# A change to a kernel

A Trainium2 kernel in raw Bass. Each change is traced through the code before it is run; then its result is given, and at the end why.

## The inputs

From the reference program:

~~~python
D_MODEL = 1024
BATCH = 1
SEQ = 512
DEPTH = 1
HEAD_DIM = 64
NSA_HEADS = 8
NSA_KV = 2
SWA_HEADS = 8
SWA_KV = 1
CMP_STRIDE = 16
CMP_LEN = 2 * CMP_STRIDE
CMP_HIDDEN = 256
SEL_LEN = 64
SEL_TOPN = 16
SEL_LOCAL = 2
NSA_WINDOW = 512
SWA_WINDOW = 128
Q_BLOCK = 128
D_FF = 2816
ROPE_THETA = 10000.0
RMS_EPS = 1e-6
FFN_HALF = 0.5
NEG_INF = -1e30
FORCE = 1e9
NSA_Q_W = NSA_HEADS * HEAD_DIM
NSA_KV_W = NSA_KV * HEAD_DIM
NSA_GATE_W = 3 * NSA_HEADS
SWA_Q_W = SWA_HEADS * HEAD_DIM
SWA_KV_W = SWA_KV * HEAD_DIM
IN_WIDTHS = (NSA_Q_W, NSA_KV_W, NSA_KV_W, NSA_KV_W, NSA_KV_W, NSA_KV_W, NSA_KV_W, NSA_GATE_W,
             SWA_Q_W, SWA_KV_W, SWA_KV_W, D_MODEL, D_MODEL)
DEPTH_2 = 2
DN_HEADS = 4
DN_DK = 128
DN_DV = 128
DN_QK = DN_HEADS * DN_DK
DN_V = DN_HEADS * DN_DV
DN_CONV = 5
CHUNK = 64
N_DIR = 2
CF_WIDTH = 512
CF_CONV = 31
N_BRANCH = 2
EPS = 1e-6
D_IN = sum(SIZES)
_drawn_inputs = setup_inputs
def setup_inputs(seed=0):
    out = dict(first_inputs(seed))
    for name, value in second_inputs(seed + 1).items():
        if name != "x":
            out[name + "_2"] = value
    return out
def setup_inputs(seed=0):
    import zlib
    import numpy as np
    out = dict(_drawn_inputs(seed))
    spreads = {}
    factors = {'norm_ffn1': 5.194,
     'norm_mix': 8.0,
     'cmp_pe_k': 8.0,
     'cmp_pe_v': 11.509,
     'swa_sinks': 41.733,
     'norm_ffn2': 6.222,
     'cf_conv_b_2': 5.419,
     'cf_ln_w_2': 3.728,
     'cf_ln_b_2': 8.0,
     'gate_b_2': 8.0,
     'dn_norm_w_2': 3.007}
    for name, (base, spread) in spreads.items():
        noise = np.random.default_rng([zlib.crc32(name.encode()), seed]).standard_normal(out[name].shape)
        drawn = base * np.exp(spread * noise) if base else spread * noise
        out[name] = jnp.asarray(drawn.astype(out[name].dtype))
    for name, factor in factors.items():
        out[name] = (out[name] * factor).astype(out[name].dtype)
    return out
~~~

## The kernel

This version passes the check below. Parts that the changes do not touch are left out, as marked.

~~~python
from collections import namedtuple
import numpy as np
import concourse.bass as bass
from concourse import mybir
F32 = mybir.dt.float32
F32R = mybir.dt.float32r
I32 = mybir.dt.int32
U8 = mybir.dt.uint8
ALU = mybir.AluOpType
ACT = mybir.ActivationFunctionType
AX = mybir.AxisListType
P = 128
S = 512
NT = S // P
D = 1024
KD = D // P
# ... lines 17 to 44 left out
_at = 0
for _name, _n in (("norm_ffn1", 8), ("norm_mix", 8), ("norm_ffn2", 8), ("norm_final", 8), ("final2", 8),
                  ("sinks", 8), ("pe_k", 16), ("pe_v", 16), ("inv_freq", 1)):
    COLS[_name] = (_at, _n)
    _at += _n
N_COLS = _at
LCOLS = {}
_at = 0
for _name, _n in (("norm", 8), ("qkv_w", 12 * QKV_TAPS), ("cf_w", 4 * CF_TAPS), ("cf_b", 4), ("ln_w", 4),
                  ("ln_b", 4), ("gate_b", 16), ("dn_w", 1), ("a_log", 8), ("dt_bias", 8)):
    LCOLS[_name] = (_at, _n)
    _at += _n
N_LCOLS = _at
MATS = ["ident", "ones", "rot", "tri_f", "tri_b", "quad", "spot"]
BASE = 32
# ... lines 60 to 65 stand in the diff
    "whi": (82048, [P, RING, UNIT], F32R),
    "wlo": (65664, [P, RING, UNIT], F32R),
    "cols": (114816, [P, N_COLS], F32),
    "mats": (115200, [P, len(MATS), P], F32),
    "lcols": (118784, [P, N_LAYER, N_LCOLS], F32),
    "rt": (120704, [P, 4, S], F32),
    "wfin": (115168, [P, 8], F32),
    "epsc": (128896, [P, 16], F32),
    "scl": (128960, [P, 8 * NT], F32),
    "wab": (129088, [P, N_LAYER, KD * 16], F32),
    "levels": (130112, [P, 2, len(LEVELS), P], U8),
    "small": (131904, [P, 10, NT, 8], F32),
    "rn": (106624, [P, S], F32),
    "rn1": (108672, [P, S], F32),
    "cosR": (110720, [P, S], F32),
    "sinR": (112768, [P, S], F32),
    "ups": (98432, [P, 2, S], F32),
    "mid": (133248, [P, NF, S], F32),
    "sil": (178304, [P, 2, S], F32),
    "mh": (182400, [P, 2, S], F32R),
# ... lines 86 to 125 left out
    "qkv": (141952, [P, 12, S], F32),
# ... lines 127 to 138 left out
    "blk_w": (195200, [P, 32, BASE], F32),
    "pick": (207488, [P, 32, BASE], F32),
    "kk": (215680, [P, 16, BASE], F32),
    "pick_b": (219776, [P, 16, BASE], F32),
    "outer": (221824, [P, 256], F32),
    "z_o": (158336, [P, 4, S], F32),
    "z_cu": (215680, [P, 4, S], F32),
    "fh": (141952, [P, 8, S], F32R),
    "fl": (199296, [P, 8, S], F32R),
}
Memory = namedtuple("Memory", [*PLACES, "ps"])
SIGNALS = (
    "wlo nl_even nl_odd unit xl xh whi eps len_sum len_root spread in_par total sums norm_row rn g_scaled "
    "u_scaled ml down rope vtok xr rot vxr vturn blk z1 in_mix cmp1 hidden kc2 cmp2 kc_raw kc_rot kcc "
# ... lines 153 to 160 stand in the diff
Signals = namedtuple("Signals", SIGNALS.split())
def col(m, name, i=0, n=1):
    return m.cols[:, COLS[name][0] + i:COLS[name][0] + i + n]
def lcl(m, l, name, i=0, n=1):
    return m.lcols[:, l, LCOLS[name][0] + i:LCOLS[name][0] + i + n]
def mat(m, name):
    return m.mats[:, MATS.index(name), :]
def heads4(row):
    return row.unsqueeze(2).broadcast_to([P, DN_H, P])
def all_heads(t):
    return t.unsqueeze(1).broadcast_to([P, DN_H, P])
def per_head(t):
    return t.rearrange("p (h c) -> p h c", h=DN_H)
DeltaBuffers = namedtuple("DeltaBuffers", "AT St Y rest vn T vt DT qd kdec U")
def delta_buffers(m, d):
    at, st = (per_head(m.rt[:, 2 * d + r, :]) for r in range(2))
    y, t, dt, qd, kdec, u = (per_head(m.dl[:, d, n, :]) for n in range(6))
# ... lines 178 to 190 left out
def mid_parts(m, i):
    return (m.mh_last[:], m.ml_last[:]) if i == NF - 1 else (m.mh[:, i % 2, :], m.ml[:, i % 2, :])
# ... lines 193 to 204 left out
def after_base(n, l, at):
    return n * (l + 1) + at + 1
# ... lines 207 to 232 left out
POINTS = ["decay", "level1", "join1", "level2", "join2", "last", "keys", "values", "out"]
Z_BANKS = (6, 7, 4)
POINT_TILES = {"decay": 3, "level1": 2, "join1": 1, "level2": 2, "join2": 1, "last": 1, "keys": 2, "values": 2, "out": 2}
SHARED_POINTS = ("level1", "join1", "level2", "join2", "values")
POINT_TAPS = {"decay": 1, "level1": 0, "level2": 1, "last": 1, "keys": 7, "out": 4}
LEAD_UNITS = 8
# ... lines 239 to 243 left out
def delta_slots():
    slots, unit, t = {}, LEAD_UNITS, 0
    places = [(i, point) for i in range(NT) for point in POINTS]
# ... lines 247 to 276 left out
def tensor_engine(pe, m, s):
    ps = m.ps
# ... lines 279 to 350 left out
    def token_sums(e):
        rows = [m.rt[:, 3, :]] if e == 3 else [m.rt[:, 3, :], square_row(m, 6, KD - 1)]
        pe.wait_ge(s.total, TOTALS[e] - (len(rows) - 1))
        for r, row in enumerate(rows):
            if r:
                keep_busy(2)
                pe.wait_ge(s.square, 8 * 7)
# ... lines 358 to 482 left out
    def attention(call):
# ... lines 484 to 489 left out
        def gates(slot):
            for n, t0, t1 in GATE_SLOTS[call][slot]:
# ... lines 492 to 496 left out
                for t in range(t0, t1):
                    ins = multiply(u0 + n, t, ps[:, 4, :], m.xh[:, t, :], m.xl[:, t, :], t == 0, t == KD - 1)
                if t1 == KD:
# ... lines 500 to 588 left out
    def merge(g):
# ... lines 590 to 609 left out
        for c in range(KD):
            pe.wait_ge(s.wlo, u0 + c + 1)
            if g == 1 and c == 2:
                pe.wait_ge(s.root, 5)
# ... lines 614 to 620 left out
    def layer(l):
# ... lines 622 to 642 left out
        def keys_by_keys(out, t):
            ts = slice(t * P, (t + 1) * P)
            for n in range(DN_H):
                ins = pe.matmul(out[:, n * P:(n + 1) * P], m.qkv[:, 4 + n, ts], m.qkv[:, 4 + n, ts], start=True,
                                stop=True)
            return ins
        for j in range(12):
# ... lines 650 to 666 left out
            if j == 8:
# ... lines 668 to 675 left out
                ins.then_inc(s.d_kk)
            if j == 10:
                pe.wait_ge(s.kk_read, 2 * l + 1)
                keys_by_keys(ps[:, 5, :], 3).then_inc(s.d_kk)
# ... lines 680 to 685 left out
        for n in range(LEAD_UNITS):
# ... lines 687 to 721 left out
    def gate_tiles(l, n, t0, t1):
# ... lines 723 to 727 left out
        for t in range(t0, t1):
            ins = multiply(u, t, ps[:, 6 + n % 2, :], m.xh[:, t, :], m.xl[:, t, :], t == 0, t == KD - 1)
        if t1 == KD:
            ins.then_inc(s.unit)
    def heads(f):
        for n in range(DN_H):
            ins = f(n, slice(n * P, (n + 1) * P))
        return ins
    def chunk(l, i):
        return [(d, 8 * l + 2 * i + d, banks(m, d), delta_buffers(m, d),
                 slice(i * P, (i + 1) * P) if d == 0 else slice((NT - 1 - i) * P, (NT - i) * P),
                 i if d == 0 else NT - 1 - i) for d in range(2)]
    def first_products(l, i):
        for d, at, X, b, ts, t in chunk(l, i):
            tri = mat(m, "tri_f" if d == 0 else "tri_b")
            g = m.small[:, 8, t, 4 * d:4 * d + 4]
            if i:
                pe.wait_ge(s.d_snew, at - 1)
# ... lines 746 to 753 stand in the diff
        for n in range(DN_H):
            for h in range(2):
                ins = pe.matmul(out[half(h), half(h, n)], lhsT[half(h), n, half(h)], rhs[half(h), n, half(h)], start=True,
                                stop=True)
        return ins
    def quarter_products(both):
        for n in range(DN_H):
            for out, lhsT, rhs, r, c in both:
                ins = pe.matmul(out[half(c), half(1 - c, n)], lhsT[half(r), n, half(c)], rhs[half(r), n, half(1 - c)],
                                start=True, stop=True)
        return ins
    def delta(l):
        nl = len(LEVELS)
        def fill(i, point):
            for n, t0, t1 in DELTA_SLOTS[i, point]:
                gate_tiles(l, n, t0, t1)
        for i in range(NT):
# ... lines 771 to 775 left out
            for d, at, X, b, ts, t in both:
# ... lines 777 to 779 left out
                heads(lambda n, hs: pe.transpose(X[2][:, hs], b.T[:, n, :], ident)).then_inc(s.d_u)
            if i:
                fill(i, "decay")
            for lv in range(1, nl):
                for d, at, X, b, ts, t in both:
                    if lv > 1:
                        pe.wait_ge(s.d_att, at + 1)
                        pe.wait_ge(s.d_t, level_event(nl, at, lv))
                        heads(lambda n, hs: pe.transpose(X[1][:, hs], b.T[:, n, :], ident)).then_inc(s.d_u)
                        pe.wait_ge(s.d_ys, level_event(nl - 1, at, lv - 1))
                    else:
                        pe.wait_ge(s.d_qd, at + 1)
                        pe.wait_ge(s.d_at, at + 1)
                    if lv == 1:
                        half_products(X[0], b.AT, b.T).then_inc(s.d_y)
                    if lv == 1:
                        heads(lambda n, hs: pe.matmul(X[1][:, hs], m.qkv[:, 4 + n, ts], m.qkv[:, n, ts], start=True,
                                                      stop=True)).then_inc(s.d_qk)
                if lv > 1:
                    quarter_products([(X[0], b.AT, b.T, d, 1 - d) for d, at, X, b, ts, t in both]).then_inc(s.d_y, 2)
                fill(i, f"level{lv}")
                for d, at, X, b, ts, t in both:
                    pe.wait_ge(s.d_us, level_event(nl, at, lv))
                    pe.wait_ge(s.d_ys, level_event(nl - 1, at, lv))
                    if lv == 1:
                        half_products(X[2], b.U, b.Y).then_inc(s.d_uy)
                if lv > 1:
                    quarter_products([(X[2], b.U, b.Y, 1 - d, 1 - d) for d, at, X, b, ts, t in both]).then_inc(s.d_uy, 2)
                fill(i, f"join{lv}")
            for d, at, X, b, ts, t in both:
                heads(lambda n, hs: pe.transpose(X[0][:, hs], m.qkv[:, 4 + n, ts], ident)).then_inc(s.d_ttk)
            for d, at, X, b, ts, t in both:
                pe.wait_ge(s.d_t, level_event(nl, at, nl))
                heads(lambda n, hs: pe.transpose(X[1][:, hs], b.T[:, n, :], ident)).then_inc(s.d_u)
                heads(lambda n, hs: pe.transpose(X[2][:, hs], m.qkv[:, 8 + n, ts], ident)).then_inc(s.d_ttv)
            fill(i, "last")
            for d, at, X, b, ts, t in both:
                pe.wait_ge(s.d_kd, at + 1)
                if i == 0:
                    pe.wait_ge(s.d_s0, 2 * l + d + 1)
                heads(lambda n, hs: pe.matmul(X[0][:, hs], m.qkv[:, 4 + n, ts], b.St[:, n, :], start=True,
                                              stop=True)).then_inc(s.d_ks)
            fill(i, "keys")
            for d, at, X, b, ts, t in both:
                pe.wait_ge(s.d_us, level_event(nl, at, nl))
                pe.wait_ge(s.d_rest, at + 1)
                heads(lambda n, hs: pe.matmul(X[1][:, hs], b.U[:, n, :], b.rest[:, n, :], start=True,
                                              stop=True)).then_inc(s.d_vn)
            fill(i, "values")
            for d, at, X, b, ts, t in both:
                pe.wait_ge(s.d_vns, at + 1)
                heads(lambda n, hs: pe.matmul(X[0][:, hs], b.kdec[:, n, :], b.vn[:, n, :], start=True,
                                              stop=True)).then_inc(s.d_s)
                pe.wait_ge(s.d_q, at + 1)
                for n in range(DN_H):
                    out = X[2][:, n * P:(n + 1) * P]
                    pe.matmul(out, b.St[:, n, :], b.qd[:, n, :], start=True, stop=False)
                    ins = pe.matmul(out, b.vn[:, n, :], b.DT[:, n, :], start=False, stop=True)
                ins.then_inc(s.d_o)
            fill(i, "out")
    warm_up()
    ffn(0)
    mixer_projections()
    for call in range(4):
        attention(call)
    merge(0)
    ffn(1)
    for l in range(N_LAYER):
        layer(l)
        merge(1 + l)
    keep_busy(3)
# ... lines 851 to 857 stand in the diff
    def step(ins):
        nonlocal steps
        ins.then_inc(s.act_step)
        steps += 1
        return steps
    def then(ins):
        act.wait_ge(s.act_step, step(ins))
    def weights_upto(u):
        nonlocal split
        while split < min(u, N_UNITS):
            slot = split % RING
            act.wait_ge((s.raw0, s.raw1, s.raw2, s.raw3)[slot], 16 * (split // RING + 1))
            act.copy(m.whi[:, slot, :], m.raw[:, slot, :]).then_inc(s.whi)
            split += 1
    def x_high(e, k):
# ... lines 873 to 879 stand in the diff
            act.activation(hi[:, k, :], m.h[:, k, :], ACT.Copy, scale=x_gain(m, e)(k)).then_inc(s.xh)
    def square(e, k):
        n = TOTALS[e] - 7 + k
        if k >= 6 and e in (1, 3):
            act.wait_ge(s.total, n - 5)
        elif k >= 3 and e not in (1, 3):
            act.wait_ge(s.total, n - 2)
        if k == 0 and e:
            act.wait_ge(s.sums, e)
        scale = m.wfin[:, k:k + 1] if e == 3 else 1.0
        act.activation(square_row(m, e, k), m.h[:, k, :], ACT.Square, scale=scale).then_inc(s.square)
    def root(e):
        if e == 3:
            act.preload_act_table_set("sqrt_and_others")
        act.wait_ge(s.sums, e + 1)
        out, of = (token_norms(m), ps[:, 6, 0:NT] if e == 3 else ps[:, 0:NT, 0]) if e in BY_TOKEN else (m.rn1[:] if e == 4 else m.rn[:], ps[:, 6, :])
        act.activation(out, of, ACT.Sqrt, bias=m.epsc[:, 9:10] if e == 3 else eps, scale=1.0 / D).then_inc(s.root)
    def norm_rows(e):
        act.wait_ge(s.norm_row, 1 if e == 3 else 3)
        act.copy(m.rn[:], ps[:, 6 if e == 3 else 5, :]).then_inc(s.rn)
    def ffn(f):
# ... lines 901 to 903 left out
        root(e)
# ... lines 905 to 908 left out
        for i in range(NF):
            weights_upto(u0 + 2 * i + AHEAD + 1)
            act.wait_ge(s.g_scaled, NF * f + i + 1)
            act.activation(m.sil[:, i % 2, :], m.sil[:, i % 2, :], ACT.Silu).then_inc(s.sil)
            weights_upto(u0 + 2 * i + AHEAD + 2)
            if i == NF - 2:
                for n in range(2):
                    act.wait_ge(s.mid, NF * f + n + 1)
                    act.copy(mid_parts(m, n)[0], m.mid[:, n, :]).then_inc(s.mh)
            if f == 0 and i in (3, 4):
                act.wait_ge(s.angle, i - 2)
                act.activation((m.sinT, m.cosT)[i - 3][:], m.ang[:, (3, 0)[i - 3], :], ACT.Sin).then_inc(s.trig)
        def middle(i):
            if 2 <= i < NF - 1:
                act.wait_ge(s.unit, u0 + 2 * NF + i - 1)
            act.wait_ge(s.mid, NF * f + i + 1)
            act.copy(mid_parts(m, i)[0], m.mid[:, i, :]).then_inc(s.mh)
# ... lines 926 to 936 left out
        for k in range(KD + 2):
            if k < KD:
                x_high(e + 1, k)
            if k >= 2:
                square(e + 1, k - 2)
    def mixer_projections():
        u0 = U0_MIX
        def features(w):
# ... lines 945 to 948 left out
            act.copy(m.hid[:, :, 0:62], turned).then_inc(s.z1)
        def hidden(w):
            x1, x2, x3 = (m.hidt[0:62, r, :] for r in range(3))
            act.wait_ge(s.cmp1, 2 * w + 1)
            act.copy(x1, ps[0:62, 7, 0:2 * P]).then_inc(s.z1)
            act.wait_ge(s.poly, w + 1)
            act.activation(x3, x2, ACT.Tanh, scale=float(np.sqrt(2 / np.pi))).then_inc(s.tanh)
        weights_upto(u0 + 3 + AHEAD)
        root(1)
        for u in range(2, 16):
            weights_upto(u0 + u + AHEAD + 1)
            if u in ROPE_AT:
# ... lines 961 to 965 left out
                act.copy(m.xr[:, u % 2, :], ps[:, u % 4, :]).then_inc(s.xr)
            if u - 1 in TURN_AT:
# ... lines 968 to 970 left out
                act.copy(m.vtok[:, :, n, :] if n < 2 else m.vsw[:], turned).then_inc(s.vtok)
# ... lines 972 to 975 left out
            if u == 8:
                act.wait_ge(s.cmp2, 1)
                act.copy(m.hid2[:, 0, 0:62], ps[:, 6, 0:62]).then_inc(s.kc_raw)
            if u == 10:
                hidden(1)
            if u == 11:
                act.wait_ge(s.vtok, 3)
                act.activation(m.gts[:], m.vsw[:, :, HD:HD + 24], ACT.Sigmoid).then_inc(s.gts_sig)
            if u == 12:
                features(1)
            if u == 13:
                act.wait_ge(s.vc_raw, 1)
                for g in range(2):
                    ins = act.copy(m.vcc[0:31, g, :], ps[0:31, 6, 128 + 64 * g:128 + 64 * g + HD])
                ins.then_inc(s.vcc)
    def attention(call):
# ... lines 992 to 995 left out
        def exponents(n):
# ... lines 997 to 1003 left out
            act.wait_ge(s.negmax, at + 1)
# ... lines 1005 to 1010 left out
        def evacuate(n):
# ... lines 1012 to 1018 left out
            act.copy(m.pt[:, n % 2, 0, 0:w], ps[:, 5, 0:w]).then_inc(s.pt0)
        def gates(slot):
            for n, t0, t1 in GATE_SLOTS[call][slot]:
                if t0 == 0:
                    weights_upto(u0 + n + AHEAD + 1)
                if t1 == KD:
# ... lines 1025 to 1029 left out
                    act.copy(m.gates[:, 4 * call + n, :], ps[:, 4, :]).then_inc(s.gate_row)
        def compressed_turn(pair):
            act.wait_ge(s.cturn, 2 * call + pair + 1)
            for hh in range(2):
                act.copy(m.ptc[0:31, hh, :], ps[0:31, 5 + hh, :]).then_inc(s.ptc)
        if nsa:
            act.wait_ge(s.csub, call + 1)
            e = m.ce[:].rearrange("p c h i n -> p (c h i) n")[:, :, 0:CMP_N]
            act.activation(e, e, ACT.Exp, scale=SCALE).then_inc(s.cexp)
# ... lines 1039 to 1043 left out
        for n in range(turns):
# ... lines 1045 to 1049 left out
            if call == 3 and n == turns // 2:
                act.wait_ge(s.o_new, 2)
                for k in range(2):
                    act.copy(m.mx_h[:, k, :], m.qall[:, k, :]).then_inc(s.mix_hi)
            if n in (turns // 2 - 1, turns - 1) and not (call == 3 and n == turns - 1):
                act.wait_ge(s.pv, first + n + 1)
                act.copy(m.qall[:, 2 * call + pair, :], ps[:, 7, :]).then_inc(s.o_new)
# ... lines 1057 to 1059 left out
    def merge(g):
        mixer = g == 0
        u0 = U0_MIX + 32 if mixer else U0_LAYER[g - 1] + L_OUT
        if mixer:
            act.wait_ge(s.o_new, 7)
            act.wait_ge(s.unit, u0)
            for k in range(2, KD):
                if k == 5:
                    act.copy(m.gates[:, 15, :], ps[:, 4, :]).then_inc(s.gate_row)
                    act.wait_ge(s.pv, A_FIRST[4])
                    act.copy(m.qall[:, 7, :], ps[:, 7, :]).then_inc(s.o_new)
                if k == 7:
                    act.wait_ge(s.o_new, 8)
                act.copy(m.xh[:, k, :], m.qall[:, k, :]).then_inc(s.mix_hi)
        y = m.m1_y if mixer else m.m2_y
        for c in range(KD):
            p = c % 2
            weights_upto(u0 + c + AHEAD + 1)
            if mixer:
                if c >= 2:
                    act.wait_ge(s.ysum, c - 1)
                act.wait_ge(s.gate_scaled, 2 * c + 2)
                for r in range(2):
                    act.activation(m.m1_sg[:, p, r, :], m.gates[:, 2 * c + r, :], ACT.Sigmoid).then_inc(s.sg)
            if g == 1 and c == 6:
                root(4)
            act.wait_ge(s.ysum, 8 * g + c + 1)
            act.copy(y[:, 2 * c, :], m.rt[:, p, :]).then_inc(s.yh)
            if g == 1 and c < 4:
                square(4, 2 * c)
                square(4, 2 * c + 1)
        u0 += 8
        e = (2, 5, 6)[g]
        for c in range(KD):
            if c:
                x_high(e, c - 1)
                square(e, c - 1)
            weights_upto(u0 + c + AHEAD + 1)
        if g == 2:
            act.preload_act_table_set("sqrt_and_others")
        x_high(e, KD - 1)
        square(e, KD - 1)
    def shared_tap(l, k):
        src, w = m.up[:, 3, k:k + S], lcl(m, l, "cf_w", CF_TAPS * 3 + k)
        if k == 0:
            act.activation(m.cu[:, 3, :], src, ACT.Identity, bias=lcl(m, l, "cf_b", 3), scale=w).then_inc(s.prod)
        else:
# ... lines 1107 to 1109 left out
    def gate_unit(l, n):
        u = gate_unit_at(l, n)
        act.wait_ge(s.unit, u + 1)
        bias = lcl(m, l, "gate_b", 8 * (n % 2) + n // 2)
        act.activation(m.sg[:, n, :], ps[:, 6 + n % 2, :], ACT.Sigmoid, bias=bias).then_inc(s.filled)
    def layer(l):
        u0 = U0_LAYER[l]
        weights_upto(u0 + AHEAD + 2)
        root((3, 5)[l])
        if l == 0:
            norm_rows(3)
            act.preload_act_table_set("sigmoid_and_others")
        for c in range(4):
            weights_upto(u0 + 2 * c + AHEAD + 1)
            act.wait_ge(s.g_scaled, 2 * NF + 4 * l + c + 1)
            act.activation(m.acc[:, c % 2, :], m.acc[:, c % 2, :], ACT.Sigmoid).then_inc(s.glu_sig)
            weights_upto(u0 + 2 * c + AHEAD + 3)
            for k in range(4 * c, 4 * c + 4) if c < 2 else ():
                act.wait_ge(s.y, 8 * l + k + 1)
# ... lines 1129 to 1134 stand in the diff
        act.wait_ge(s.zero, l + 1)
        def qkv_silu(j):
            act.wait_ge(s.qconv, 12 * l + j + 1)
            act.activation(m.qkv[:, QKV_ORDER[j], :], m.acc[:, j % 2, :], ACT.Silu).then_inc(s.qkv)
            if j < 8:
                act.wait_ge(s.qkv, 12 * l + j + 1)
                sq = m.rt[:, j, :] if j < 4 else m.sqq[:, j - 4, :]
                act.activation(sq, m.qkv[:, QKV_ORDER[j], :], ACT.Square).then_inc(s.sq_qkv)
        def inverse_lengths(count, bank, scale):
            act.wait_ge(s.len_sum, count)
            then(act.activation(ps[:, bank, :], ps[:, bank, :], ACT.Ln, bias=eps, scale=scale))
            act.activation(m.roots[:], ps[:, bank, :], ACT.Exp, scale=-0.5).then_inc(s.len_root)
        def diagonal_blocks(t, bank):
            for q in range(P // BASE):
                rows = slice(q * BASE, (q + 1) * BASE)
                ins = act.copy(m.kk[rows, 4 * t:4 * t + 4, :], per_head(ps[rows, bank, :])[:, :, rows])
            return ins
        for j in range(12):
# ... lines 1153 to 1158 left out
                act.wait_ge(s.ab_t, l + 1)
                ab = ps[:, 4, 0:16 * NT].rearrange("p (t n) -> p t n", t=NT)
                act.activation(m.small[:, 9], ab[:, :, 8:16], ACT.Sigmoid)
                act.activation(m.small[:, 7, 0, :], lcl(m, l, "a_log", 0, 8), ACT.Exp).then_inc(s.decay)
            if j == 3:
                act.wait_ge(s.soft_dve, 2 * l + 1)
                act.activation(m.small[:, 2], m.small[:, 1], ACT.Exp, scale=-1.0).then_inc(s.soft_act)
            if j == 5:
                act.wait_ge(s.soft_dve, 2 * l + 2)
                act.activation(m.small[:, 5], m.small[:, 3], ACT.Ln).then_inc(s.soft_act)
            if j < POOL_TAPS_QKV:
                shared_tap(l, j)
            if j == 9:
                act.wait_ge(s.cum, l + 1)
# ... lines 1173 to 1187 stand in the diff
            if n == 0:
                inverse_lengths(3 * l + 2, 0, 1.0)
                act.wait_ge(s.cum_s, 3 * l + 1)
                act.activation(m.dsm[:, 2], m.dsm[:, 0], ACT.Exp).then_inc(s.cum_s)
                act.activation(m.dsm[:, 3], m.dsm[:, 1], ACT.Exp)
                act.wait_ge(s.cum_d, 2 * l + 1)
                act.activation(m.dsm[:, 4], m.dsm[:, 4], ACT.Exp).then_inc(s.cum_s)
            if n == FIRST_PRODUCTS:
                decays(l, 0)
            gate_unit(l, n)
        delta(l)
        def z_unit(n):
            u = u0 + L_Z + n
            weights_upto(u + AHEAD + 1)
            act.wait_ge(s.unit, u + 1)
            z = m.z_o if n < 4 else m.z_cu
            act.activation(z[:, n % 4, :] if n < 7 else ps[:, Z_BANKS[1], :], ps[:, Z_BANKS[n % 3], :], ACT.Silu).then_inc(s.filled)
        def split_rows(k):
            src = m.o[:, k, :] if k < 4 else m.cu[:, k - 4, :]
            act.wait_ge(s.z_used, 8 * l + k + 1)
            act.copy(m.fh[:, k, :], src).then_inc(s.mix_hi)
        weights_upto(u0 + L_Z + AHEAD + 1)
        act.wait_ge(s.d_onew, 8 * l + 8)
        act.wait_ge(s.d_snew, 8 * l + 8)
# ... lines 1212 to 1217 stand in the diff
        z_unit(3)
        weights_upto(u0 + L_Z + 4 + AHEAD + 1)
        for c in range(4):
            act.wait_ge(s.cu_c, 4 * l + c + 1)
            act.activation(m.rt[:, c, :], m.cu[:, c, :], ACT.Square).then_inc(s.cu_sq)
        z_unit(4)
        z_unit(5)
        for k in range(4):
            split_rows(k)
        weights_upto(u0 + L_Z + 6 + AHEAD + 1)
        act.wait_ge(s.var, l + 1)
        then(act.activation(ps[:, 5, :], ps[:, 5, :], ACT.Ln, bias=eps, scale=1.0 / (4 * P)))
        act.activation(ps[:, 5, :], ps[:, 5, :], ACT.Exp, scale=-0.5).then_inc(s.root_cu)
        z_unit(6)
# ... lines 1232 to 1240 left out
        act.copy(m.fh[:, 7, :], ps[:, Z_BANKS[1], :]).then_inc(s.mix_hi)
        weights_upto(u0 + L_OUT + AHEAD + 1)
    def decays(l, i):
        if i == 0:
            act.wait_ge(s.cum_d, 2 * l + 2)
        for d, at, X, b, t in chunk(l, i):
            cum = m.dsm[:, 0, t, 4 * d:4 * d + 4]
            act.wait_ge(s.d_pre, after_base(1, l, at))
            if i:
                act.wait_ge(s.d_o, at - 1)
            for n in range(DN_H):
                ins = act.activation(b.DT[:, n, :], X[0][:, n, :], ACT.Relu, bias=cum[:, n:n + 1], scale=-1.0)
            then(ins)
            act.activation(b.DT, b.DT, ACT.Exp, scale=-1.0).then_inc(s.d_dec)
            act.activation(b.qd, X[0], ACT.Exp).then_inc(s.d_qd)
    def chunk(l, i):
        return [(d, 8 * l + 2 * i + d, [per_head(x) for x in banks(m, d)], delta_buffers(m, d),
                 i if d == 0 else NT - 1 - i) for d in range(2)]
    def delta(l):
        nl = len(LEVELS)
        pooled = POOL_TAPS_QKV
        def fill(i, point):
            nonlocal pooled
# ... lines 1264 to 1271 stand in the diff
        act.wait_ge(s.cum_s, 3 * l + 3)
# ... lines 1273 to 1278 stand in the diff
                for d, at, X, b, t in both:
                    act.wait_ge(s.d_y, level_event(nl - 1, at, lv))
                    act.copy(b.Y, X[0]).then_inc(s.d_ys)
                fill(i, f"level{lv}")
                fill(i, f"join{lv}")
            for d, at, X, b, t in both:
                ekd = m.dsm[:, 4, t, 4 * d:4 * d + 4]
                act.wait_ge(s.d_ttk, at + 1)
                for n in range(DN_H):
                    ins = act.activation(b.kdec[:, n, :], X[0][:, n, :], ACT.Copy, scale=ekd[:, n:n + 1])
                ins.then_inc(s.d_kd)
            for d, at, X, b, t in both:
                act.wait_ge(s.d_ttv, at + 1)
                act.copy(b.vt, X[2]).then_inc(s.d_vt)
            fill(i, "last")
            fill(i, "keys")
            for d, at, X, b, t in both:
                act.wait_ge(s.d_vn, at + 1)
                act.copy(b.vn, X[1]).then_inc(s.d_vns)
            fill(i, "values")
            for d, at, X, b, t in both:
                et = m.dsm[:, 3, t, 4 * d:4 * d + 4]
                act.wait_ge(s.d_o, at + 1)
# ... lines 1302 to 1311 left out
    for k in range(KD):
        square(0, k)
# ... lines 1314 to 1325 left out
    root(6)
    norm_rows(6)
def vector_engine(dve, m, s):
    ps = m.ps
# ... lines 1330 to 1344 left out
    def add_square(e, k):
        n = TOTALS[e] - 7 + k
        dve.wait_ge(s.square, 8 * e + k + 1)
# ... lines 1348 to 1350 left out
    def inverse(e):
        rn = token_norms(m) if e in BY_TOKEN else m.rn1[:] if e == 4 else m.rn[:]
        dve.wait_ge(s.root, e + 1)
# ... lines 1354 to 1361 left out
    def rope_table(n):
# ... lines 1363 to 1379 left out
        dve.tensor_scalar(r, r, -float(np.float32(np.pi)), None, ALU.max).then_inc(s.angle)
    def ffn(f):
# ... lines 1382 to 1384 left out
        def middle(i):
            hi, lo = mid_parts(m, i)
            dve.wait_ge(s.mh, NF * f + i + 1)
            dve.tensor_tensor(lo, m.mid[:, i, :], hi.bitcast(F32), ALU.subtract).then_inc(s.ml)
        for i in range(NF):
            p = i % 2
            dve.wait_ge(s.unit, u0 + 2 * i + 1)
            if i >= 2:
                dve.wait_ge(s.mid, NF * f + i - 1)
            dve.tensor_tensor(m.sil[:, p, :], ps[:, 2 * p, :], m.rn[:], ALU.mult).then_inc(s.g_scaled)
            dve.wait_ge(s.unit, u0 + 2 * i + 2)
            dve.tensor_tensor(m.ups[:, p, :], ps[:, 2 * p + 1, :], m.rn[:], ALU.mult).then_inc(s.u_scaled)
            dve.wait_ge(s.sil, NF * f + i + 1)
            dve.wait_ge(s.u_scaled, NF * f + i + 1)
            dve.tensor_tensor(m.mid[:, i, :], m.sil[:, p, :], m.ups[:, p, :], ALU.mult).then_inc(s.mid)
# ... lines 1400 to 1417 left out
    def mixer_projections():
        u0 = U0_MIX
        dve.wait_ge(s.trig, 2)
# ... lines 1421 to 1463 left out
        def hidden(w):
# ... lines 1465 to 1468 left out
            dve.tensor_tensor(x2, x2, x1, ALU.mult).then_inc(s.poly)
            dve.wait_ge(s.tanh, w + 1)
            then(dve.tensor_scalar(x3, x3, 0.5, 0.5, ALU.mult, ALU.add))
            dve.tensor_tensor(x1, x3, x1, ALU.mult).then_inc(s.hidden)
        for u in range(2, 16):
# ... lines 1474 to 1493 left out
            if u == 12:
                dve.wait_ge(s.gts_sig, 1)
# ... lines 1496 to 1499 left out
    def attention(call):
# ... lines 1501 to 1506 left out
        def exponents(n):
# ... lines 1508 to 1520 left out
            if nsa:
                dve.tensor_scalar(nm, mx, -SCALE, None, ALU.mult).then_inc(s.negmax)
            else:
# ... lines 1524 to 1526 left out
                dve.tensor_tensor(m.st[:, p, 4, 2:4], sinks, mx, ALU.subtract).then_inc(s.negmax)
# ... lines 1528 to 1544 left out
        if nsa:
# ... lines 1546 to 1556 left out
            dve.tensor_tensor(e, e, wide(0), ALU.subtract).then_inc(s.csub)
            dve.wait_ge(s.cexp, call + 1)
# ... lines 1559 to 1587 left out
    def mixer_low(k):
        hi, lo = mixer_parts(m, k)
        dve.wait_ge(s.mix_hi, k + 1)
        dve.tensor_tensor(lo, m.qall[:, k, :], hi.bitcast(F32), ALU.subtract).then_inc(s.mix_lo)
    def merge(g):
# ... lines 1593 to 1605 left out
            sg = [m.m1_sg[:, p, r, :] if mixer else m.sg[:, 2 * c + r, :] for r in range(2)]
            for r in range(2):
                t = step(dve.tensor_tensor(sg[r], sg[r], ps[:, bank + r, :], ALU.mult))
            settle(t)
            y = m.rt[:, p, :]
            dve.tensor_tensor(y, sg[0], sg[1], ALU.add).then_inc(s.ysum)
            dve.wait_ge(s.yh, 8 * g + c + 1)
            dve.tensor_tensor(out[:, 2 * c + 1, :], y, out[:, 2 * c, :].bitcast(F32), ALU.subtract).then_inc(s.yl)
            for k in (2 * c, 2 * c + 1) if g == 1 and c < 4 else ():
                if k:
                    add_square(4, k)
            if g == 1 and c == 6:
                inverse(4)
        u0 += 8
# ... lines 1620 to 1625 stand in the diff
        for c in range(KD):
            dve.wait_ge(s.unit, u0 + c + 1)
            if g == 1:
                dve.wait_ge(s.h_scaled, c + 1)
            dve.tensor_tensor(m.h[:, c, :], m.h[:, c, :], ps[:, 4 + c % 4, :], ALU.add).then_inc(s.h_new)
            if c:
                if g < 2:
                    x_low(e, c - 1)
                if c > 1:
                    add_square(e, c - 1)
            if g == 1 and c < KD - 1:
                scale_h(c + 1)
        if g < 2:
            x_low(e, KD - 1)
            add_square(e, KD - 1)
    def layer(l):
# ... lines 1642 to 1710 left out
        def unit_length(n, bank):
            tile = QKV_ORDER[n]
            dve.wait_ge(s.spread, 3 * l + 1 + n // 4)
            dve.scalar_tensor_tensor(out=m.qkv[:, tile, :], in0=m.qkv[:, tile, :], scalar=P ** -0.5 if tile < 4 else 1.0,
# ... lines 1715 to 1719 left out
        def pick_rows():
# ... lines 1721 to 1725 left out
            for d in range(2):
                dve.memset(delta_buffers(m, d).St, 0.0).then_inc(s.d_s0)
# ... lines 1728 to 1732 left out
        def block_matrices():
# ... lines 1734 to 1736 left out
            dve.wait_ge(s.kk_read, 2 * l + 2)
# ... lines 1738 to 1754 left out
        for j in range(12):
# ... lines 1756 to 1760 left out
            if j >= 2:
                dve.wait_ge(s.qkv, 12 * l + j - 1)
# ... lines 1763 to 1811 left out
        def low_part(n):
            src = m.o[:, n, :] if n < 4 else m.cu[:, n - 4, :]
            dve.wait_ge(s.mix_hi, 8 * l + 8 + n + 1)
# ... lines 1815 to 1828 left out
        for n in range(4, 7):
            times_z(n)
            if n > 4:
                low_part(n - 1)
        low_part(6)
        last = ps[:, Z_BANKS[1], :]
        dve.wait_ge(s.filled, 24 * l + GATE_UNITS + 8)
        dve.wait_ge(s.cu_silu, 4 * l + 4)
        dve.tensor_tensor(last, m.cu[:, 3, :], last, ALU.mult).then_inc(s.z_used)
        dve.wait_ge(s.mix_hi, 8 * l + 16)
        dve.wait_ge(s.z_used, 8 * l + 8)
        dve.tensor_tensor(m.fl[:, 7, :], last, m.fh[:, 7, :].bitcast(F32), ALU.subtract).then_inc(s.mix_lo)
    def chunk(l, i):
        return [(d, 8 * l + 2 * i + d, [per_head(x) for x in banks(m, d)], delta_buffers(m, d),
                 i if d == 0 else NT - 1 - i) for d in range(2)]
# ... lines 1844 to 1851 stand in the diff
            dve.wait_ge(s.d_qk, at + 1)
            dve.tensor_tensor(b.DT, X[1], b.DT, ALU.mult).then_inc(s.d_att)
    def triangles(l, i):
        for d, at, X, b, t in chunk(l, i):
            tri = mat(m, "tri_f" if d == 0 else "tri_b")
            dve.wait_ge(s.d_att, at + 1)
            dve.tensor_tensor(b.DT, b.DT, all_heads(tri), ALU.mult)
    def start_inverse(l, i, d):
        d, at, X, b, t = chunk(l, i)[d]
        at_block = 16 * d + 4 * t
        w = m.blk_w[:, at_block:at_block + 4, :].unsqueeze(2).broadcast_to([P, DN_H, P // BASE, BASE])
        mask = m.levels[:, d, 0, :].rearrange("p (q c) -> p q c", c=BASE).unsqueeze(1)
        dve.wait_ge(s.d_t0, at + 1)
        dve.copy_predicated(b.T.rearrange("p h (q c) -> p h q c", c=BASE),
                            mask.broadcast_to([P, DN_H, P // BASE, BASE]), w).then_inc(s.d_t)
    def delta(l, cf_tap):
        nl = len(LEVELS)
        taps = list(DELTA_TAPS)
        def conv(point):
            n = POINT_TAPS[point]
# ... lines 1872 to 1874 left out
        for i in range(NT):
# ... lines 1876 to 1880 left out
            for lv in range(1, nl + 1):
                for d, at, X, b, t in both:
                    be = m.small[:, 9, t, 4 * d:4 * d + 4]
                    dve.wait_ge(s.d_u, level_event(nl, at, lv))
                    dve.tensor_tensor(b.U, X[2 if lv == 1 else 1], heads4(be), ALU.mult).then_inc(s.d_us)
# ... lines 1886 to 1892 left out
                if lv < nl:
                    for d, at, X, b, t in both:
                        dve.wait_ge(s.d_uy, level_event(nl - 1, at, lv))
# ... lines 1896 to 1898 left out
            for d, at, X, b, t in both:
                eg = m.dsm[:, 2, t, 4 * d:4 * d + 4]
                dve.wait_ge(s.d_ks, at + 1)
# ... lines 1902 to 1905 left out
                ins.then_inc(s.d_rest)
            conv("keys")
            for d, at, X, b, t in both:
                o = m.o[:, :, t * P:(t + 1) * P]
                dve.wait_ge(s.d_o, at + 1)
# ... lines 1911 to 1916 left out
                dve.wait_ge(s.d_s, at + 1)
# ... lines 1918 to 1946 left out
def pool_engine(pool, m, s):
# ... lines 1948 to 1977 left out
    def delta(l):
        pooled = POOL_TAPS_QKV
        def fill(i, point):
            for n, t0, t1 in DELTA_SLOTS[i, point]:
                if t0 == 0:
                    weights_upto(U0_LAYER[l] + L_GATE + n + AHEAD + 1)
        for i in range(NT):
            both = [(d, 8 * l + 2 * i + d, delta_buffers(m, d), i if d == 0 else NT - 1 - i) for d in range(2)]
            for d, at, b, t in both:
                if i:
                    pool.wait_ge(s.d_vn, at - 1)
                else:
                    pool.wait_ge(s.qkv, 12 * l + 12)
                    pool.wait_ge(s.l2, 8 * l + 8)
                pool.tensor_copy(b.T, all_heads(mat(m, "ident"))).then_inc(s.d_t0)
            for d, at, b, t in both:
                pool.wait_ge(s.d_qd, at + 1)
                pool.tensor_tensor(b.qd, b.qd, m.qkv[:, 0:4, t * P:(t + 1) * P], ALU.mult).then_inc(s.d_q)
            for point in POINTS:
                fill(i, point)
                if point in SHARED_POINTS and pooled < CF_TAPS:
# ... lines 1999 to 2007 left out
    for l in range(N_LAYER):
# ... lines 2009 to 2020 left out
        weights_upto(u0 + L_GATE + LEAD_UNITS + AHEAD)
# ... lines 2022 to 2027 left out
def sync_engine(sp, m, s, a):
    raw = (s.raw0, s.raw1, s.raw2, s.raw3)
    for u in range(N_UNITS):
        slot = u % RING
        if u == 2 * RING:
            sp.dma_start(m.ang[:, 0, :].bitcast(I32), a["pos"]).then_inc(s.in_par, 16)
        if u == 4 * RING:
            sp.dma_start(m.msk[:], a["masks"]).then_inc(s.in_mix, 16)
            sp.dma_start(m.w2k[:], a["w2k"]).then_inc(s.in_mix, 16)
            sp.dma_start(m.w2v[:], a["w2v"]).then_inc(s.in_mix, 16)
            sp.dma_start(m.wab[:], a["wab"].rearrange("l p k n -> p l (k n)")).then_inc(s.in_mix, 16)
            sp.dma_start(m.levels[:], a["levels"]).then_inc(s.in_mix, 16)
        if u == 6 * RING:
            sp.dma_start(m.w1k[:], a["w1"][0]).then_inc(s.in_mix, 16)
        if u == U0_MIX + 4:
# ... lines 2043 to 2049 stand in the diff
            sp.wait_ge(s.unit, u - RING + 1)
        sp.dma_start(m.raw[:, slot, :], a["stream"][u]).then_inc(raw[slot], 16)
    for k in range(6):
        sp.wait_ge(s.h_out, k + 1)
        sp.dma_start(a["outT"][:, k:k + 1, :], m.h[:, k:k + 1, :]).then_inc(s.out_dma, 16)
    sp.wait_ge(s.out_dma, 16 * KD)
def scalar_stores(act, m, s, a):
    for n, k in enumerate((6, 7)):
        act.wait_ge(s.h_end, n + 1)
        act.dma_start(a["outT"][:, k:k + 1, :], m.h[:, k:k + 1, :]).then_inc(s.out_dma, 16)
# ... lines 2060 to 2066 stand in the diff
    places = [nc.alloc_sbuf_tensor_at(name, shape, dtype, offset=at) for name, (at, shape, dtype) in PLACES.items()]
    m = Memory(*places, nc.alloc_psum_tensor("ps", [P, 8, S], F32))
    s = Signals(*[nc.alloc_semaphore("s_" + name) for name in Signals._fields])
# ... lines 2070 to 2076 stand in the diff
def layout(x):
    f = np.float32
    def proj(w):
        k, n = w.shape
        return w.reshape(k // P, P, n // P, P).transpose(2, 1, 0, 3).reshape(n // P, P, k)
    def down(w):
        return w.reshape(w.shape[0] // P, P, D)
    def pairs(*ws):
        return np.stack(ws, 1).reshape(-1, P, ws[0].shape[-1])
    def ffn(g, u, d):
        return [pairs(proj(g), proj(u)), down(d)]
    units = ffn(x["ffn1_gate"][0], x["ffn1_up"][0], x["ffn1_down"][0])
    w = x["w_in"][0]
    widths = (512, 128, 128, 128, 128, 128, 128, 24, 512, 64, 64, 1024, 1024)
    nq, kc, vc, ksl, vsl, kwn, vwn, ng, sq, sk, sv, ga, gb = np.split(w, np.cumsum(widths)[:-1], axis=1)
# ... lines 2092 to 2098 left out
    for l in range(N_LAYER):
        w = x["w_in_2"][l]
        qkv, za, al, bl, val, glu, zb, gt = np.split(w, np.cumsum((1536, 512, 8, 8, 512, 512, 512)), axis=1)
# ... lines 2102 to 2105 left out
        units += [pairs(proj(glu), proj(val)), proj(qkv)[QKV_ORDER], gates, proj(za), proj(zb),
# ... lines 2107 to 2155 left out
    valid = (np.arange(S).reshape(NT, P).T >= 31) * 1.0
    masks = np.concatenate([causal, band, vis, valid], 1).astype(f)
    w1 = [x[n][0].reshape(16, P, 2 * P).transpose(1, 0, 2) for n in ("cmp_k_w1", "cmp_v_w1")]
    w2 = [x[n][0].reshape(2, P, HD).transpose(1, 0, 2) for n in ("cmp_k_w2", "cmp_v_w2")]
    w2k = np.concatenate([w2[0], w2[0]], 2)
    ca = np.ascontiguousarray
    return {"stream": ca(stream), "xT": ca(x["x"][0].T.reshape(KD, P, S).transpose(1, 0, 2)), "cols": ca(cols),
            "lcols": ca(np.stack(lc, 1)), "mats": ca(mats), "levels": ca(levels), "masks": ca(masks),
            "w1": ca(np.stack(w1)), "w2k": ca(w2k), "w2v": ca(w2[1]), "wab": ca(np.stack(wab)),
            "pos": ca(np.tile(x["positions"].reshape(1, S), (P, 1)))}
def kernel(**inputs):
    import concourse.bacc as bacc
    from concourse.bass_utils import run_bass_kernel_spmd
    arrays = layout({k: np.asarray(v) for k, v in inputs.items()})
# ... lines 2170 to 2175 stand in the diff
    out = r.results[0]["outT"]
    return np.ascontiguousarray(out.transpose(1, 0, 2).reshape(D, S).T).reshape(1, S, D)
~~~

## The check

Each version is built for the chip and then run in the instruction-level simulator with its race detector on. The run must end, and the outputs must be finite and agree with the reference within bounds. A version can fail by a data race, a semaphore race, a deadlock, NaN or inf, wrong values, a read of memory that it has not written, or a refusal by the build. The simulator fills memory that was never written with NaN and refuses most reads of bytes that still belong to an earlier tile.

## Change 1, to the kernel above

~~~diff
--- before.py
+++ after.py
@@ -60,6 +60,7 @@
 LEVELS = [BASE, 32, 64]
 PLACES = {
     "h": (16512, [P, KD, S], F32),
+    "kk_all": (16512, [P, NT, S], F32),
     "xh": (32896, [P, KD, S], F32R),
     "xl": (49280, [P, KD, S], F32R),
     "raw": (65664, [P, RING, UNIT], F32),
@@ -153,8 +154,8 @@
     "vc_raw gate_row cmask expd score probs pt0 pt1 ptc turned o_new pv cw cturn vcc gts cscore ysum mix_lo "
     "h_new yl up wab_lo ab qconv ab_raw ab_t sq_qkv ab_read decay gl l2 cum d_kk kk_read picked d_pre d_min "
     "filled o_sq conv shared mean cu_sq var o_dn d_snew d_vns d_onew d_t d_u d_att d_ys d_qd d_at d_y d_qk "
-    "d_us d_uy d_ttk d_ttv d_kd d_s0 d_ks d_rest d_vn d_s d_q d_o act_step raw0 raw1 raw2 raw3 in_h0 in_h1 "
-    "in_h2 in_h3 square root sil mid mh angle trig poly tanh gts_sig negmax csub cexp mix_hi "
+    "d_us d_uy d_ttk d_ttv d_kd d_s0 d_ks d_rest d_vn d_s d_q d_o act_step raw0 raw1 raw2 raw3 in_h0 h_spilled "
+    "h_loaded in_h3 square root sil mid mh angle trig poly tanh gts_sig negmax csub cexp mix_hi "
     "gate_scaled sg yh prod glu_sig y nh zero qkv soft_dve soft_act cum_s d_dec cum_d z_used cu_c root_cu cu_n "
     "cu_silu d_vt dve_step rms d_st h_scaled d_t0 h_out h_end out_dma "
 )
@@ -746,8 +747,6 @@
                 pe.wait_ge(s.d_vns, at - 1)
             heads(lambda n, hs: pe.matmul(X[0][:, hs], g[:, n:n + 1].broadcast_to([P, P]), tri, start=True,
                                           stop=True)).then_inc(s.d_pre)
-            heads(lambda n, hs: pe.matmul(X[1][:, hs], m.qkv[:, 4 + n, ts], m.qkv[:, 4 + n, ts], start=True,
-                                          stop=True)).then_inc(s.d_kk)
     def half(h, n=0):
         return slice(n * P + 64 * h, n * P + 64 * h + 64)
     def half_products(out, lhsT, rhs):
@@ -851,7 +850,7 @@
     token_sums(6)
     keep_busy(2)
     norm_rows(6)
-def scalar_engine(act, m, s):
+def scalar_engine(act, m, s, a):
     ps = m.ps
     eps = m.epsc[:, 0:1]
     split = steps = 0
@@ -873,7 +872,7 @@
         hi = m.xh if e < 3 else m.fh
         if e == 0:
             if k % 2 == 0:
-                act.wait_ge((s.in_h0, s.in_h1, s.in_h2, s.in_h3)[k // 2], 32 if k == 0 else 16)
+                act.wait_ge((s.in_h0, s.h_spilled, s.h_loaded, s.in_h3)[k // 2], 32 if k == 0 else 16)
         else:
             act.wait_ge(s.h_new, H_EVENT[e] + k + 1)
         if e < 6:
@@ -1129,6 +1128,8 @@
                 act.copy(m.xh[:, k, :], m.rt[:, k % 4, :]).then_inc(s.nh)
                 if k in (1, 5):
                     weights_upto(u0 + 2 * c + AHEAD + 4)
+        act.wait_ge(s.y, 8 * l + 8)
+        act.dma_start(a["spare"], m.h[:, 0:4, :]).then_inc(s.h_spilled, 16)
         act.wait_ge(s.ab, l + 1)
         act.copy(m.acc[0:16, 2, :], ps[0:16, 4, :]).then_inc(s.ab_raw)
         act.wait_ge(s.up, 4 * l + 4)
@@ -1173,15 +1174,19 @@
                 cum = m.dsm[:, 0].rearrange("p t (d n) -> p d t n", d=2)
                 act.copy(cum, ps[:, 4, 0:32].rearrange("p (d t n) -> p d t n", d=2, t=NT))
                 act.copy(m.dsm[:, 1], ps[:, 4, 32:64].rearrange("p (t n) -> p t n", t=NT)).then_inc(s.cum_s)
-                act.wait_ge(s.d_kk, 8 * l + 2 * l + 1)
+                act.wait_ge(s.d_kk, 2 * l + 1)
+                act.wait_ge(s.h_spilled, 16 * (l + 2))
                 for t in range(3):
                     ins = diagonal_blocks(t, 5 + t)
+                for t in range(3):
+                    ins = act.copy(m.kk_all[:, t, :], ps[:, 5 + t, :])
                 ins.then_inc(s.kk_read)
             if j == 11:
                 act.wait_ge(s.d_min, l + 1)
                 act.activation(m.blk_l[:], m.blk_l[:], ACT.Exp).then_inc(s.d_dec)
-                act.wait_ge(s.d_kk, 8 * l + 2 * l + 2)
-                diagonal_blocks(3, 5).then_inc(s.kk_read)
+                act.wait_ge(s.d_kk, 2 * l + 2)
+                diagonal_blocks(3, 5)
+                act.copy(m.kk_all[:, 3, :], ps[:, 5, :]).then_inc(s.kk_read)
         qkv_silu(11)
         for n in range(LEAD_UNITS):
             weights_upto(u0 + L_GATE + n + AHEAD + 1)
@@ -1212,6 +1217,9 @@
         for c in range(4):
             act.activation(m.rt[:, c, :], m.o[:, c, :], ACT.Square).then_inc(s.o_sq)
         z_unit(0)
+        act.wait_ge(s.d_at, 8 * l + 8)
+        act.wait_ge(s.h_spilled, 16 * (l + 2))
+        act.dma_start(m.h[:, 0:4, :], a["spare"]).then_inc(s.h_loaded, 16)
         z_unit(1)
         inverse_lengths(3 * l + 3, 0, 1.0 / P)
         z_unit(2)
@@ -1264,8 +1272,10 @@
             for n, t0, t1 in DELTA_SLOTS[i, point]:
                 if t0 == 0:
                     weights_upto(U0_LAYER[l] + L_GATE + n + AHEAD + 1)
-                if t1 == KD:
+                if t1 == KD and (point != "out" or i == NT - 1):
                     gate_unit(l, n)
+            if point == "level1" and i:
+                gate_unit(l, LEAD_UNITS + 2 * i - 1)
             if point in SHARED_POINTS and pooled < CF_TAPS:
                 shared_tap(l, pooled)
                 pooled += 1
@@ -1273,6 +1283,7 @@
         for i in range(NT):
             both = chunk(l, i)
             if i:
+                act.preload_act_table_set("natural_log_exp_and_others")
                 decays(l, i)
             fill(i, "decay")
             for lv in range(1, nl):
@@ -1620,6 +1631,8 @@
         def scale_h(c):
             dve.scalar_tensor_tensor(out=m.h[:, c, :], in0=m.h[:, c, :], scalar=col(m, "norm_final", c), in1=m.rn1[:],
                                      op0=ALU.mult, op1=ALU.mult).then_inc(s.h_scaled)
+        if g:
+            dve.wait_ge(s.h_loaded, 16 * (g + 1))
         if g == 1:
             scale_h(0)
         e = (2, 5, 6)[g]
@@ -1844,8 +1857,8 @@
     def decayed_keys(l, i):
         for d, at, X, b, t in chunk(l, i):
             dve.wait_ge(s.d_dec, after_base(1, l, at))
-            dve.wait_ge(s.d_kk, after_base(2, l, at))
-            dve.scalar_tensor_tensor(out=b.AT, in0=X[1], scalar=-1.0, in1=b.DT, op0=ALU.mult,
+            dve.wait_ge(s.kk_read, 2 * l + 2)
+            dve.scalar_tensor_tensor(out=b.AT, in0=per_head(m.kk_all[:, t, :]), scalar=-1.0, in1=b.DT, op0=ALU.mult,
                                      op1=ALU.mult).then_inc(s.d_at)
     def decayed_scores(l, i):
         for d, at, X, b, t in chunk(l, i):
@@ -2043,7 +2056,7 @@
             sp.wait_ge(s.unit, U0_MIX)
             sp.dma_start(m.w1v[:], a["w1"][1]).then_inc(s.in_par, 16)
         if u == 1:
-            sp.dma_start(m.h[:, 2:4, :], a["xT"][:, 2:4, :]).then_inc(s.in_h1, 16)
+            sp.dma_start(m.h[:, 2:4, :], a["xT"][:, 2:4, :]).then_inc(s.h_spilled, 16)
         if u == 2:
             sp.dma_start(m.h[:, 6:8, :], a["xT"][:, 6:8, :]).then_inc(s.in_h3, 16)
         if u >= RING:
@@ -2060,7 +2073,7 @@
 def scalar_loads(act, m, s, a):
     act.dma_start(m.cols[:], a["cols"]).then_inc(s.in_h0, 16)
     act.dma_start(m.h[:, 0:2, :], a["xT"][:, 0:2, :]).then_inc(s.in_h0, 16)
-    act.dma_start(m.h[:, 4:6, :], a["xT"][:, 4:6, :]).then_inc(s.in_h2, 16)
+    act.dma_start(m.h[:, 4:6, :], a["xT"][:, 4:6, :]).then_inc(s.h_loaded, 16)
     act.dma_start(m.mats[:], a["mats"]).then_inc(s.in_par, 16)
     act.dma_start(m.lcols[:], a["lcols"]).then_inc(s.in_par, 16)
 def program(nc, a):
@@ -2070,7 +2083,7 @@
     scalar_loads(nc.scalar, m, s, a)
     sync_engine(nc.sync, m, s, a)
     tensor_engine(nc.tensor, m, s)
-    scalar_engine(nc.scalar, m, s)
+    scalar_engine(nc.scalar, m, s, a)
     scalar_stores(nc.scalar, m, s, a)
     vector_engine(nc.vector, m, s)
     pool_engine(nc.gpsimd, m, s)
@@ -2170,6 +2183,7 @@
     nc = bacc.Bacc("TRN2", target_bir_lowering=False, num_devices=1)
     a = {n: nc.dram_tensor("in_" + n, v.shape, mybir.dt.from_np(v.dtype), kind="ExternalInput").ap()
          for n, v in arrays.items()}
+    a["spare"] = nc.dram_tensor("spare", (P, NT, S), F32, kind="Internal").ap()
     a["outT"] = nc.dram_tensor("outT", (P, KD, S), F32, kind="ExternalOutput").ap()
     program(nc, a)
     r = run_bass_kernel_spmd(nc, [{"in_" + n: v for n, v in arrays.items()}], core_ids=[0])
~~~

### Trace

1. Hunks in order.
   - `PLACES`: `kk_all` at 16512, the address of `h`.
   - `SIGNALS`: `in_h1` and `in_h2` become `h_spilled` and `h_loaded`.
   - PE `first_products`: the keys-by-keys product into X[1] and its `d_kk` increment go.
   - `scalar_engine` takes `a`, and `x_high` uses the new names.
   - Scalar `layer`: spill of `h[:, 0:4]` to `spare`.
   - At j 9 and 11: `d_kk` counts shrink, copies of banks 5, 6, 7 and 5 go into `kk_all`, and there is a wait on `h_spilled`.
   - After `z_unit(0)`: reload of `h[:, 0:4]`.
   - Scalar `fill`: the sigmoid at "out" is deferred to "level1". A table preload comes before `decays`.
   - DVE `merge`: wait on `h_loaded`.
   - `decayed_keys`: reads `kk_all` after `kk_read`.
   - The two input loads are renamed, and `spare` is declared in DRAM.

2. Space. `kk_all` is 4*512*4 = 8192 bytes per partition, 16512 to 24704, exactly `h[:, 0:4, :]`. `h` runs to 32896. No growth; the overlap is intended and needs ordering.

3. Counts of `h_spilled`. The load at u == 1 gives 16. The spill of l = 0 gives 32 and that of l = 1 gives 48. The waits are `16 * (l + 2)` = 32 and 48. Can the first 16 mix with a spill? `x_high(0, 2)` on the scalar queue waits for 16 long before the spill is issued there. Exact.

4. Counts of `h_loaded`. `scalar_loads` gives 16 and the reloads give 32 and 48. `x_high(0, 4)` waits for 16. DVE waits `16 * (g + 1)` = 32 for g = 1 and 48 for g = 2. Exact.

5. Is the spill ordered after the last writer of `h`? It waits `s.y` at 8l+8, whose increments follow the normalised rows being formed from `h`; the producing lines are left out. The later DVE writes of `h` in `merge` come after the DVE wait. The copies into `kk_all` wait for `h_spilled` at 16*(l+2), so the DMA read is finished. Closed by `act.wait_ge(s.h_spilled, 16 * (l + 2))`.

6. Spare in DRAM. The reload waits for the spill. The spill of l = 1 waits `s.y` at 16, and those rows follow merge(1) on DVE, which waited `h_loaded` 32. The write after the reload's read is ordered.

7. `d_kk` for l = 0: the PE gives 1 at j == 8 and 2 at j == 10. The scalar waits are 1 and 2. For l = 1 they are 3 and 4. Only these increments remain, since the eight per layer in `first_products` are gone, and the DVE wait on them is gone too. `kk_read` reaches 2l+1 after three full copies and 2l+2 after the fourth. ScalarE is a strict FIFO, and the increment is on the last copy.

8. `decayed_keys` waits `kk_read` 2l+2 and reads `kk_all[:, t, :]`. The removed product used `ts` for the same t, NT-1-i for d = 1. One SBUF input replaces a PSUM input; `kk_all` and `DT` both start at partition 0, so the Vector operands share a quadrant. Legal.

9. X[1] after the removal. Its first write in a chunk is now the query product at lv == 1, behind `d_qd` and `d_at` at + 1. Its last reader in the previous chunk is `act.copy(b.vn, X[1])`, and `first_products` keeps the wait `d_vns` at - 1. For i = 0, `d_at` implies `kk_read` 2l+2, after the scalar reads of bank 4 at j == 9. Ordered.

10. Deferred sigmoid. For i = 1, 2, 3 "level1" evacuates units 9, 11, 13 and "out" of the last chunk does unit 15. Would that be the unit ending at each "out"? Sixteen tiles per full chunk make two units, so the numbers fit if each chunk ends on a boundary. The lines of `delta_slots` that place tiles are left out. Unit 9 is in bank 7. Unit 11, the next in bank 7, starts at "join2" under the sixteen-tile layout, after "level1". No failure is shown.

11. Reload against readers of `kk_all`. `act.wait_ge(s.d_at, 8 * l + 8)` covers all eight DVE reads of the layer. The write of `h` cannot overtake them. That side closes.

12. Reload against later readers of `h`. DVE is covered from `scale_h(0)` on. Which other engine reads `h` in `merge`? In scalar `merge(1)`, inside the first loop, stands `if g == 1 and c < 4: square(4, 2 * c)`, then `square(4, 2 * c + 1)`. `square` runs `act.activation(square_row(m, e, k), m.h[:, k, :], ACT.Square, ...)`. So c = 0 reads `h[:, 0]` and `h[:, 1]`, and c = 1 reads `h[:, 2]` and `h[:, 3]`, all bytes of the reload.

13. Which waits stand before it? Before c = 0: `s.ysum` 9, and for k = 0 `s.sums` 4. At k = 3 comes `s.total`, fed by DVE adds of squares. Does any of them imply `h_loaded` 32? The DVE wait for 32 stands after `u0 += 8`'s neighbourhood, just before `if g == 1: scale_h(0)`, hence after all eight `ysum` increments and all `add_square(4, k)`. `ysum` 9 therefore precedes that wait. `h_loaded` is a new name, so no unchanged left-out line can wait on it, and the changed lines show only `x_high` at 16 and DVE at 32 or 48.

14. Does issue on the scalar queue order it? The DMA was issued by the same engine after `z_unit(0)`. The Trainium skill's DMA page makes the completion semaphore the ordering an author has: data has landed once the full increment arrived. The issuing queue goes on past a DMA, so the later ACTIVATE is not ordered with its write. The hidden scalar lines 1232 to 1240 cannot supply this wait either.

15. For g = 2 the scalar squares use e = 6 and follow `x_high`'s or `square`'s DVE-updated `h`; DVE waited for 48 there. The gap is confined to merge(1).

16. Weighing. The reload is issued long before merge(1), so values would probably be right in time, but four ScalarE reads of `h[:, 0:4]` have no path from the DMA's completion. Counts, deadlock and operand legality close on the printed lines. The unit layout is the residual doubt. The expected first failure is a race between the reload's write and `square(4, 0)`.

Verdict before the run: it fails with a data race (chance of passing: 10 in 100).

### Result

The version failed with a data race.

~~~text
RaceCondition: Single-core race (core 0)
READ(h_49) without proper synchronization with prior op WRITE(h_49) that updates s_h_loaded to 32, but this READ only waited on s_h_loaded >= 16. The prior op is SDMA packets on HWDGE queue of Activation (qActDynamicHW) engines 0,1,2,3,4,5,6,7,8,9,10,11,12,13,14,15 (#6 on engine 0).
Prior Instruction I-13157 : ACT DMACopy wait:S[s_h_spilled]>=32 out=[dt.float32@h_49_set:[[4096, 128], [1, 2048]]] in=[dt.float32@spare_set:[[2048, 128], [1, 2048]]] queue=qActDynamicHW mode=Copy oob_is_err=True cce_op=AluOpType.bypass single_packet=False ant_dge_precooked=True  update:S[s_h_loaded]+=16
Current Instruction I-13231 : ACT Activation wait:S[s_sums]>=4 out=[dt.float32@rt_59_set+1536:[[2048, 128], [1, 512]]] in=[dt.float32@h_49_set:[[4096, 128], [1, 512]], 0, 1, 0] func=ActivationFunctionType.Square  update:S[s_square]++1
~~~

## Trying a fix

Steps 12 to 14 hold. The message's WRITE(h_49) is layer 0's reload, raising s_h_loaded to 32. Its READ is `square(4, 0)` in `merge(1)`, with only 16 known and s_sums>=4 waited. ScalarE must wait for 32 before the four squares that read `h[:, 0:4]`.

~~~diff
--- before.py
+++ after.py
@@ -1086,4 +1086,5 @@
             act.copy(y[:, 2 * c, :], m.rt[:, p, :]).then_inc(s.yh)
             if g == 1 and c < 4:
+                act.wait_ge(s.h_loaded, 32)
                 square(4, 2 * c)
                 square(4, 2 * c + 1)
~~~

The initial load and layer 0's reload make exactly 32, so the wait covers the whole reload before any of the squares. The reload depends on nothing in `merge(1)`, so no cycle arises, and the increment to 48 is issued on the same queue after this wait. No count or space changes. What remains is a fault hidden behind the first, in layer 1 or in the deferred sigmoids, whose tile placement is not printed. Chance of passing: 88 in 100.

The patched version passed the check.

The run confirms that the wait for 32 closes the reported race and that no other fault shows in this check; the patched version was not run on a chip. The patch cures the fault and keeps the whole change. Standing inside `if g == 1 and c < 4:`, the wait is met four times, and the last three add no order. No other printed reader needs mending.

## Why change 1 failed

The Trainium skill's DMA page gives the rule: data has landed only at the full completion count, and issuing the DMA from the ScalarE queue does not order a later ScalarE read after its write. Before the change, no printed line wrote `h[:, 0:4]` between `ffn(1)` and `scale_h(0)`, so these squares needed no such wait. On a chip the order is likewise missing, so a square could read stale `kk_all` bytes; many units of work lie between, so wrong values would likely be rare.

The trace in hindsight. The forecast was right. Steps 12 to 14 decided it: the reader, the DVE wait placed after all eight `ysum` increments, and the issuing queue giving no order. Step 9 holds: the two copies out of bank 4 at j == 9 stand on ScalarE before both `kk_read` increments. Step 10 rests on left-out lines of `delta_slots`, and step 5 on the left-out producer of `s.y`. The patched version passes with the gate deferral and the spill as they stand, which settles both doubts for the simulator.

To carry over. When a change parks a buffer in DRAM and reloads it by DMA, list every engine that next reads or writes those rows, the issuing engine included, and find for each a wait on the reload's full count ahead of its first access, made by that engine itself or by another engine whose later signal it waits for.
